# A change to a kernel

A Trainium2 kernel in Tile for eight cores. Each change is traced through the code before it is run; then its result is given, and at the end why.

## The inputs

From the reference program:

~~~python
D_MODEL = 1024
BATCH = 1
SEQ = 512
DEPTH = 2
MIX_W = 768
XATT_HEADS = 4
XATT_DH = 64
XATT_W = XATT_HEADS * XATT_DH
MEM_LEN = 256
CONV_K = 3
ML_HEADS = 6
ML_DH = MIX_W // ML_HEADS
CHUNK = 128
D_IN_CONV = 3 * MIX_W + XATT_W
D_IN_MLSTM = 4 * MIX_W + 2 * ML_HEADS + XATT_W
N_CONV = (DEPTH + 1) // 2
N_MLSTM = DEPTH // 2
N_EXPERTS = 32
N_GROUPS = 8
EXPERTS_PER_GROUP = N_EXPERTS // N_GROUPS
TOP_K = 2
D_FF = 512
MOE_BLOCK = 128
ALPHA = (2.0 * DEPTH) ** 0.25
BETA = (8.0 * DEPTH) ** -0.25
LN_EPS = 1e-5
kernel_name = "hybrid_conv_mlstm_xattn_moe_deepnorm"
_drawn_inputs = setup_float32
def setup_float32(seed: int = 0) -> dict:
    key = jax.random.key(0)
    ks = jax.random.split(key, 20)
    f32 = jnp.float32
    nrm = lambda k, s, sc: jax.random.normal(k, s, f32) * sc
    gate_i = nrm(ks[5], (N_MLSTM, ML_HEADS), 0.1)
    gate_f = jax.random.uniform(ks[6], (N_MLSTM, ML_HEADS), f32, 3.0, 6.0)
    return {
        "x": nrm(ks[0], (BATCH, SEQ, D_MODEL), 1.0),
        "mem": nrm(ks[1], (BATCH, MEM_LEN, D_MODEL), 1.0),
        "conv_w_in": nrm(ks[2], (N_CONV, D_MODEL, D_IN_CONV), D_MODEL ** -0.5),
        "conv_w": nrm(ks[3], (N_CONV, CONV_K, MIX_W), CONV_K ** -0.5),
        "mlstm_w_in": nrm(ks[4], (N_MLSTM, D_MODEL, D_IN_MLSTM), D_MODEL ** -0.5),
        "mlstm_gate_b": jnp.concatenate([gate_i, gate_f], axis=-1),
        "mlstm_norm_g": 1.0 + nrm(ks[7], (N_MLSTM, MIX_W), 0.02),
        "w_kv_mem": nrm(ks[8], (DEPTH, D_MODEL, 2 * XATT_W), D_MODEL ** -0.5),
        "w_out": nrm(ks[9], (DEPTH, MIX_W + XATT_W, D_MODEL), (MIX_W + XATT_W) ** -0.5 * BETA),
        "ln1_g": 1.0 + nrm(ks[10], (DEPTH, D_MODEL), 0.02),
        "ln1_b": nrm(ks[11], (DEPTH, D_MODEL), 0.02),
        "ln2_g": 1.0 + nrm(ks[12], (DEPTH, D_MODEL), 0.02),
        "ln2_b": nrm(ks[13], (DEPTH, D_MODEL), 0.02),
        "router_w": nrm(ks[14], (D_MODEL, N_EXPERTS), D_MODEL ** -0.5),
        "router_b": nrm(ks[15], (N_EXPERTS,), 0.01),
        "w_gate": nrm(ks[16], (DEPTH, N_EXPERTS, D_MODEL, D_FF), D_MODEL ** -0.5),
        "w_up": nrm(ks[17], (DEPTH, N_EXPERTS, D_MODEL, D_FF), D_MODEL ** -0.5),
        "w_down": nrm(ks[18], (DEPTH, N_EXPERTS, D_FF, D_MODEL), D_FF ** -0.5 * BETA),
    }
def setup_float32(seed=0):
    import zlib
    import numpy as np
    out = dict(_drawn_inputs(seed))
    spreads = {}
    factors = {'mlstm_norm_g': 3.743}
    for name, (base, spread) in spreads.items():
        noise = np.random.default_rng([zlib.crc32(name.encode()), seed]).standard_normal(out[name].shape)
        drawn = base * np.exp(spread * noise) if base else spread * noise
        out[name] = __import__('jax').numpy.asarray(drawn.astype(out[name].dtype))
    for name, factor in factors.items():
        out[name] = (out[name] * factor).astype(out[name].dtype)
    return out
def setup_inputs():
    return {k: jnp.asarray(v).astype(jnp.bfloat16) for k, v in setup_float32(0).items()}
~~~

## The kernel

This version passes the check below. Parts that the changes do not touch are left out, as marked.

~~~python
from concourse import bass, mybir
BF = mybir.dt.bfloat16
F32 = mybir.dt.float32
U32 = mybir.dt.uint32
ALU = mybir.AluOpType
ACTF = mybir.ActivationFunctionType
AX = mybir.AxisListType
ALPHA = 4.0 ** 0.25
EPS = 1e-5
GROUPS = [list(range(8))]
NEG = -1e30
def input_shard_spec():
# ... lines 13 to 18 left out
def kernel(tc, ins, outs):
# ... lines 20 to 22 left out
    V, S, G, T, SP = nc.vector, nc.scalar, nc.gpsimd, nc.tensor, nc.sync
    import contextlib
    with contextlib.ExitStack() as st, nc.allow_non_contiguous_dma(reason="head and column slices"):
        const = st.enter_context(tc.sbuf_pool(name="const", bufs=1))
        wpool = st.enter_context(tc.sbuf_pool(name="wexp", bufs=12))
        act = st.enter_context(tc.sbuf_pool(name="act", bufs=1))
        tmp = st.enter_context(tc.sbuf_pool(name="tmp", bufs=2))
        ps = st.enter_context(tc.psum_pool(name="ps", bufs=4))
        pt = st.enter_context(tc.psum_pool(name="pt", bufs=1))
        pacc = st.enter_context(tc.psum_pool(name="pacc", bufs=1))
        def mmps():
            return ps.tile([128, 512], F32, name="mm")
        xrow = act.tile([128, 4, 1024], BF, name="xrow", tag="xa8")
        xsrc = ins["x"][0].rearrange("(i p) d -> p i d", p=128)
        for i in range(4):
            (S if i % 2 else SP).dma_start(out=xrow[:, i], in_=xsrc[:, i])
        wc = act.tile([128, 8, 352], BF, name="wc", tag="wmix")
        cwi = ins["conv_w_in"][0]
        SP.dma_start(
            out=wc[:, :, 288:352],
            in_=cwi[:, bass.ds((pid // 2) * 64 + 2304, 64)].rearrange("(k p) f -> p k f", p=128),
        )
        wk = ins["w_kv_mem"]
        wkv0 = act.tile([128, 8, 96], BF, name="wkv0", tag="wif4")
        mrow = act.tile([128, 2, 1024], BF, name="mrow", tag="m4a")
        S.dma_start(out=mrow[:], in_=ins["mem"][0].rearrange("(i p) d -> p i d", p=128))
        SP.dma_start(out=wkv0[:, :, 0:64], in_=wk[0][:, bass.ds((pid // 2) * 64, 64)].rearrange("(k p) f -> p k f", p=128))
        SP.dma_start(out=wkv0[:, :, 64:96], in_=wk[0][:, bass.ds(pid * 32 + 256, 32)].rearrange("(k p) f -> p k f", p=128))
        for j in (1, 2, 0):
            SP.dma_start(
                out=wc[:, :, j * 96 : (j + 1) * 96],
                in_=cwi[:, bass.ds(pid * 96 + j * 768, 96)].rearrange("(k p) f -> p k f", p=128),
            )
        cwb = const.tile([96, 3], BF, name="cwb")
        SP.dma_start(out=cwb[:], in_=ins["conv_w"][0][:, bass.ds(pid * 96, 96)].rearrange("t p -> p t"))
        xz = const.tile([128, 512], BF, name="xz")
        for fh in range(2):
            SP.dma_start(out=xz[fh * 64 : fh * 64 + 64, :], in_=ins["x"][0][bass.ds(pid * 64, 64), fh * 512 : fh * 512 + 512])
        rwb = const.tile([128, 8, 32], BF, name="rwb")
# ... lines 62 to 76 stand in the diff
        G.memset(identf[:], 0.0)
        G.affine_select(out=identf[:], in_=identf[:], compare_op=ALU.not_equal, fill=1.0, base=0, pattern=[[-1, 128]], channel_multiplier=1)
        ident = const.tile([128, 128], BF, name="ident")
        V.tensor_copy(out=ident[:], in_=identf[:])
        ident2 = const.tile([128, 4, 64], BF, name="ident2")
        G.memset(ident2[:], 0.0)
        sumq = const.tile([128, 16], F32, name="sumq")
        V.tensor_reduce(out=sumq[:], in_=identf[:].rearrange("p (r q) -> p q r", r=8), axis=AX.X, op=ALU.add)
        for i in range(4):
            V.tensor_copy(out=ident2[:, i, 16 * i : 16 * i + 16], in_=sumq[:])
        ustrict = const.tile([128, 128], BF, name="ustrict")
        G.memset(ustrict[:], 1.0)
        G.affine_select(out=ustrict[:], in_=ustrict[:], compare_op=ALU.is_gt, fill=0.0, base=0, pattern=[[1, 128]], channel_multiplier=-1)
        onesb = const.tile([128, 128], BF, name="onesb")
# ... lines 91 to 97 stand in the diff
        V.tensor_copy(out=swapf[:, 0:64], in_=identf[:, 64:128])
        V.tensor_copy(out=swapf[:, 64:128], in_=identf[:, 0:64])
        aident = const.tile([128, 128], F32, name="aident")
        V.tensor_scalar(out=aident[:], in0=identf[:], scalar1=ALPHA, scalar2=None, op0=ALU.mult)
        iotap = const.tile([128, 64], F32, name="iotap")
        G.iota(iotap[:], pattern=[[1, 64]], base=10000, channel_multiplier=0, allow_small_or_imprecise_dtypes=True)
        thr = const.tile([128, 8], F32, name="thr")
# ... lines 105 to 114 stand in the diff
        G.memset(epsc[:], EPS)
        one1 = const.tile([1, 1], F32, name="one1")
        G.memset(one1[:], 1.0)
        hist = []
        def sync_dep(inst, on, why):
            if isinstance(on, list):
                for o in on:
                    sync_dep(inst, o, why)
                return
            tc.add_manual_dep(
                inst.ins, on.ins.name,
                mybir.DependencyInfo(mybir.DependencyClass.Sync, mybir.DependencyReason.DATA),
                reason=why,
            )
        def stream(pieces, after=None):
            for dst, src in pieces:
                i = SP.dma_start(out=dst, in_=src)
                if len(hist) >= 3:
                    sync_dep(i, hist[-3], "at most three streamed loads in flight")
                if after is not None:
                    sync_dep(i, after, "behind the exchange")
                hist.append(i)
        def expert_pieces(l):
            res, pieces = {}, []
            for e0 in (0, 2):
                for e, i in ((e0, 0), (e0, 1), (e0 + 1, 0), (e0 + 1, 1), (e0, 2), (e0 + 1, 2)):
                    t = wpool.tile([128, 4, 1024] if i == 2 else [128, 8, 512], BF, name="wx")
                    res[e, i] = t
                    src = ins[("w_gate", "w_up", "w_down")[i]][l, e].rearrange("(k p) f -> p k f", p=128)
                    n = 2 if i == 2 else 4
                    for h in range(2):
                        pieces.append((t[:, n * h : n * h + n], src[:, n * h : n * h + n]))
            return res, pieces
        def wout_pieces(l):
            t = act.tile([128, 8, 1024], BF, name="wout")
            w = ins["w_out"][l]
# ... lines 151 to 160 left out
        def transpose_block(dst, srcs, evac):
            p = pt.tile([128, 4, 128], BF, name="tr")
            for i, s in enumerate(srcs):
                T.transpose(p[:, i, :], s, ident[:])
            evac(out=dst, in_=p[:, 0 : len(srcs), :])
        def exchange(dst, src, stream=None, **kw):
            with tc.collective(replica_groups=GROUPS, shared_outs=[dst], sems=1, stream=stream) as cc:
# ... lines 168 to 177 left out
        def warm(n, after):
            p = mmps()
            for i in range(n):
                m = T.matmul(out=p[:], lhsT=ident[:], rhs=xz[:], start=True, stop=True, skip_group_check=True)
                if i == 0:
                    sync_dep(m, after, "not before the exchange")
        def layer_norm(z, g, b, name, first="b"):
            bs = tmp.tile([128, 6], F32, name="bs")
            V.bn_stats(out=bs[:], in_=z[:])
            sp = mmps()
            T.matmul(out=sp[:, 0:6], lhsT=identf[:], rhs=bs[:], start=True, stop=True)
            T.matmul(out=sp[:, 6:12], lhsT=swapf[:], rhs=bs[:], start=True, stop=True)
            mv = tmp.tile([128, 2], F32, name="mv")
            V.bn_aggr(out=mv[:], in_=sp[:, 0:12])
            ve = tmp.tile([128, 1], F32, name="ve")
            V.tensor_scalar(out=ve[:], in0=mv[:, 1:2], scalar1=EPS, scalar2=None, op0=ALU.add)
            rs = tmp.tile([128, 1], F32, name="rs")
            G.tensor_tensor(out=rs[:], in0=ve[:], in1=mhalf[:, 0:1], op=ALU.pow)
            t1 = tmp.tile([128, 512], F32, name="t1", tag="f512")
            V.scalar_tensor_tensor(out=t1[:], in0=z[:], scalar=mv[:, 0:1], in1=g[:], op0=ALU.subtract, op1=ALU.mult)
            xb = act.tile([128, 512], BF, name="xb")
            xf = None if first == "only b" else act.tile([128, 512], F32, name=name + "f", tag="xres")
            def scaled(o, lo, hi):
                return V.scalar_tensor_tensor(out=o[:, lo:hi], in0=t1[:, lo:hi], scalar=rs[:, 0:1], in1=b[:, lo:hi], op0=ALU.mult, op1=ALU.add)
            if first == "f":
                for h in (0, 256):
                    scaled(xf, h, h + 256)
                done = S.copy(out=xb[:], in_=xf[:])
            elif first == "b":
                done = scaled(xb, 0, 512)
                scaled(xf, 0, 512)
            else:
                for h in (0, 256):
                    done = scaled(xb, h, h + 256)
            return xf, xb, done
        def resid(xf, after=None):
# ... lines 214 to 218 left out
        def softmax_pT(q, kT, base, pT):
            for half in range(2):
                sc = mmps()
                for i in range(2):
                    t0 = (half * 2 + i) * 128
# ... lines 224 to 228 left out
                sm = tmp.tile([128, 2], F32, name="sm")
                p = tmp.tile([128, 2, 256], BF, name="p")
                for i in range(2):
                    S.activation(out=p[:, i], in_=sc[:, i * 256 : i * 256 + 256], func=ACTF.Exp, bias=nmx[:, i : i + 1], scale=0.125, accum_out=sm[:, i : i + 1])
                rc = tmp.tile([128, 2], F32, name="rc")
                V.reciprocal(out=rc[:], in_=sm[:])
                for i in range(2):
                    V.tensor_scalar(out=p[:, i], in0=p[:, i], scalar1=rc[:, i : i + 1], scalar2=None, op0=ALU.mult)
                tp = pt.tile([128, 4, 128], BF, name="tr")
                for m in range(2):
                    for i in range(2):
                        T.transpose(tp[:, m * 2 + i, :], p[:, i, m * 128 : m * 128 + 128], ident[:])
                V.tensor_copy(out=pT[:, :, half * 256 : half * 256 + 256], in_=tp[:].rearrange("p (m i) t -> p m (i t)", m=2))
        def out_proj(z, hall, w):
            for r in range(8):
                for fh in range(2):
                    T.matmul(out=z[fh * 64 : fh * 64 + 64, :], lhsT=hall[:, r, :], rhs=w[:, r, fh * 512 : fh * 512 + 512], start=False, stop=(r == 7), skip_group_check=True)
        def router(x1f):
            x1T = tmp.tile([128, 4, 128], F32, name="x1T", tag="f512")
            p = mmps()
            for c in range(4):
                T.transpose(p[:, c * 128 : c * 128 + 128], x1f[:, c * 128 : c * 128 + 128], identf[:])
            S.copy(out=x1T[:, 0:2].rearrange("p c t -> p (c t)"), in_=p[:, 0:256])
            V.tensor_copy(out=x1T[:, 2:4].rearrange("p c t -> p (c t)"), in_=p[:, 256:512])
            lg = mmps()
            for i, (c, fh) in enumerate((c, fh) for c in range(4) for fh in range(2)):
                T.matmul(out=lg[0:64, 0:32], lhsT=x1T[:, c, fh * 64 : fh * 64 + 64], rhs=rwf[:, fh * 4 + c, :], start=(i == 0), stop=(i == 7))
            sc = tmp.tile([64, 32], F32, name="sc")
            lgdone = S.activation(out=sc[:], in_=lg[0:64, 0:32], func=ACTF.Sigmoid)
            sel = tmp.tile([64, 8, 2, 2], F32, name="sel")
            self_ = sel[:].rearrange("p g a b -> p (g a b)")
            V.tensor_tensor(out=self_, in0=sc[:], in1=rbf[:], op=ALU.add)
            M = tmp.tile([64, 8, 2], F32, name="M")
            A = tmp.tile([64, 8, 2], F32, name="A")
            V.tensor_tensor(out=M[:], in0=sel[:, :, :, 0], in1=sel[:, :, :, 1], op=ALU.max)
            V.tensor_tensor(out=A[:], in0=sel[:, :, :, 0], in1=sel[:, :, :, 1], op=ALU.add)
            gs = tmp.tile([64, 8], F32, name="gs")
            ga = tmp.tile([64, 8], F32, name="ga")
            V.tensor_tensor(out=gs[:], in0=M[:, :, 0], in1=M[:, :, 1], op=ALU.add)
            V.tensor_tensor(out=ga[:], in0=A[:, :, 0], in1=A[:, :, 1], op=ALU.max)
            V.tensor_tensor(out=gs[:], in0=gs[:], in1=ga[:], op=ALU.max)
            mx8 = tmp.tile([64, 8], F32, name="mx8")
            ix8 = tmp.tile([64, 8], U32, name="ix8")
            V.max(out=mx8[:], in_=gs[:])
            V.max_index(out=ix8[:], in_max=mx8[:], in_values=gs[:])
            pen = tmp.tile([64, 8], F32, name="pen")
            V.tensor_tensor(out=pen[:], in0=iota[0:64, 0:8], in1=ix8[:, 0:1].to_broadcast([64, 8]), op=ALU.not_equal)
            V.scalar_tensor_tensor(
                out=sel[:].rearrange("p g a b -> p g (a b)"), in0=pen[:].unsqueeze(2).to_broadcast([64, 8, 4]), scalar=NEG,
                in1=sel[:].rearrange("p g a b -> p g (a b)"), op0=ALU.mult, op1=ALU.add,
            )
            mx8b = tmp.tile([64, 8], F32, name="mx8b")
            ix8b = tmp.tile([64, 8], U32, name="ix8b")
            V.max(out=mx8b[:], in_=self_)
            V.max_index(out=ix8b[:], in_max=mx8b[:], in_values=self_)
            oh = tmp.tile([64, 2, 32], F32, name="oh")
            V.tensor_tensor(out=oh[:], in0=iota[0:64, 0:32].unsqueeze(1).to_broadcast([64, 2, 32]), in1=ix8b[:, 0:2].unsqueeze(2).to_broadcast([64, 2, 32]), op=ALU.is_equal)
            gn = act.tile([64, 8, 2, 4], F32, name="gn")
            gdone = V.tensor_tensor(
                out=gn[:].rearrange("p g c e -> p c g e"), in0=oh[:].rearrange("p c (g e) -> p c g e", g=8),
                in1=sc[:].rearrange("p (g e) -> p g e", g=8).unsqueeze(1).to_broadcast([64, 2, 8, 4]), op=ALU.mult,
            )
            return gn, gdone, lgdone
        def moe(l, x1f, x1b, xdone, wts, ln2, pieces):
            xall = act.tile([128, 8, 512], BF, name="xall", tag="xa8")
            exchange(xall[:], x1b[:], repeat="R (g q) f -> S (R q) g f", sizes={"q": 16})
            stream(pieces[0], xdone)
            gn, gdone, lgdone = router(x1f)
            gall = act.tile([128, 4, 8], F32, name="gall")
# ... lines 298 to 304 stand in the diff
            V.tensor_scalar(out=memv, in0=g4[:], scalar1=0.0, scalar2=None, op0=ALU.is_gt)
            rp = mmps()
            T.matmul(out=rp[:, 0:16], lhsT=ustrict[:], rhs=memx[:, 12:28], start=True, stop=False)
            for s in range(1, 4):
                T.matmul(out=rp[:, 0:16], lhsT=onesb[:], rhs=memx[:, 12 - 4 * s : 28 - 4 * s], start=False, stop=(s == 3))
            for s in range(4):
                T.matmul(out=rp[:, 16:20], lhsT=onesb[:], rhs=memv[:, s], start=(s == 0), stop=(s == 3))
            rk = act.tile([128, 16], F32, name="rk")
            V.scalar_tensor_tensor(out=rk[:], in0=memx[:, 12:28], scalar=1e4, in1=rp[:, 0:16], op0=ALU.mult, op1=ALU.add)
            msc = act.tile([128, 8, 512], BF, name="msc", tag="ms8")
            rkv = rk[:].rearrange("p (s e) -> p s e", s=4)
            ghl = act.tile([128, 4, 4, 2], BF, name="ghl")
            def gates_prep():
                gsum = act.tile([128, 4], F32, name="gsum")
                V.tensor_reduce(out=gsum[:], in_=g4[:], axis=AX.X, op=ALU.add)
                V.tensor_scalar(out=gsum[:], in0=gsum[:], scalar1=1e-37, scalar2=None, op0=ALU.max)
                V.reciprocal(out=gsum[:], in_=gsum[:])
                V.tensor_tensor(out=g4[:], in0=g4[:], in1=gsum[:].unsqueeze(2).to_broadcast([128, 4, 4]), op=ALU.mult)
                V.tensor_copy(out=ghl[:, :, :, 0], in_=g4[:])
                V.tensor_tensor(out=ghl[:, :, :, 1], in0=g4[:], in1=ghl[:, :, :, 0], op=ALU.subtract)
                cm = act.tile([128, 1], F32, name="cm")
                V.tensor_reduce(out=cm[:], in_=rp[:, 16:20], axis=AX.X, op=ALU.max)
                ov = act.tile([128, 8], F32, name="ov")
                V.tensor_scalar(out=ov[:], in0=thr[:], scalar1=cm[:, 0:1], scalar2=None, op0=ALU.is_lt)
                V.tensor_reduce(out=cm[:], in_=ov[:], axis=AX.X, op=ALU.add)
# ... lines 330 to 332 left out
            def block(first, wget, after_sel=None):
                sel = act.tile([128, 4, 4, 64], BF, name="selm", tag="pT")
                for s in range(4):
                    V.tensor_tensor(out=sel[:, s], in0=iotap[:].unsqueeze(1).to_broadcast([128, 4, 64]), in1=rkv[:, s].unsqueeze(2).to_broadcast([128, 4, 64]), op=ALU.is_equal)
                selv = sel[:].rearrange("p s e t -> p s (e t)")
                xg = act.tile([128, 8, 256], BF, name="xg")
                for j in range(4):
                    xp = mmps()
                    for i in range(2):
                        k = 2 * j + i
                        fh, c = divmod(k, 4)
                        for s in range(4):
                            T.matmul(out=xp[:, i * 256 : i * 256 + 256], lhsT=xall[:, fh * 4 + s, c * 128 : c * 128 + 128], rhs=selv[:, s], start=(s == 0), stop=(s == 3))
                    (V.tensor_copy if j % 2 else S.copy)(out=xg[:, 2 * j : 2 * j + 2].rearrange("p c t -> p (c t)"), in_=xp[:])
                nb = after_sel() if after_sel else None
                gsl = act.tile([128, 2], F32, name="gsl")
                gp = mmps()
                for pr in range(2):
                    for a in range(2):
                        e = 2 * pr + a
                        for s in range(4):
                            T.matmul(out=gp[a * 64 : a * 64 + 64, pr * 2 : pr * 2 + 2], lhsT=sel[:, s, e], rhs=ghl[:, s, e], start=(s == 0), stop=(s == 3))
                V.tensor_reduce(out=gsl[:], in_=gp[:, 0:4].rearrange("p (r h) -> p r h", r=2), axis=AX.X, op=ALU.add)
                selT = act.tile([128, 2, 4, 128], BF, name="selT", tag="ut")
                for pr in range(2):
                    transpose_block(selT[:, pr], [selv[:, s, pr * 128 : pr * 128 + 128] for s in range(4)], V.tensor_copy)
                yb = act.tile([128, 2, 2, 512], BF, name="yb", tag="m4a")
                for pr in range(2):
                    hs = []
                    for a in range(2):
                        e = 2 * pr + a
                        gu = mmps()
                        for i in range(2):
                            w = wget(e, i)
                            for m in range(4):
                                for k in range(8):
                                    T.matmul(
# ... lines 370 to 377 left out
                    y = [pacc.tile([128, 512], F32, name="a1"), pacc.tile([128, 512], F32, name="a2")]
# ... lines 379 to 404 left out
            mdone = [None, None]
# ... lines 406 to 434 left out
        def col_proj(wcols, m, rhs):
            p = mmps()
            for k in range(8):
                T.matmul(out=p[0:m, :], lhsT=wcols(k), rhs=rhs(k), start=(k == 0), stop=(k == 7))
            return p
        x0 = lambda k: xT[:, k]
        hT = act.tile([128, 512], BF, name="hT")
        wout0, wo_p = wout_pieces(0)
        wts0, wx_p = expert_pieces(0)
        stream(wo_p + wx_p[:3])
        ln10 = ln_params("ln1_", 0)
        ln20 = ln_params("ln2_", 0)
        qp = col_proj(lambda k: wc[:, k, 288:352], 64, x0)
        q0 = act.tile([64, 512], BF, name="q0", tag="qT")
        qdone = S.copy(out=q0[:], in_=qp[0:64, :])
        memT = act.tile([128, 8, 256], BF, name="memT")
        for k in range(0, 8, 2):
            transpose_block(
                memT[:, k : k + 2].rearrange("p k (i t) -> p (k i) t", i=2),
                [mrow[:, i, kk * 128 : kk * 128 + 128] for kk in (k, k + 1) for i in range(2)],
                V.tensor_copy if k % 4 else S.copy,
            )
        def kv(wkv, kcols, vcols, name, after=None):
            kp = mmps()
            for k in range(8):
                m = T.matmul(out=kp[0:kcols, 0:256], lhsT=wkv[:, k, 0:kcols], rhs=memT[:, k], start=(k == 0), stop=(k == 7))
                if k == 0 and after is not None:
                    sync_dep(m, after, "in the shadow of the exchange")
            kT = act.tile([kcols, 256], BF, name="kT" + name)
            S.copy(out=kT[:], in_=kp[0:kcols, 0:256])
            v = act.tile([128, 2, vcols], BF, name="v" + name)
            vp = mmps()
            for mt in range(2):
                for k in range(8):
                    T.matmul(out=vp[:, mt * 128 : mt * 128 + vcols], lhsT=memT[:, k, mt * 128 : mt * 128 + 128], rhs=wkv[:, k, kcols : kcols + vcols], start=(k == 0), stop=(k == 7))
            for mt in range(2):
                V.tensor_copy(out=v[:, mt], in_=vp[:, mt * 128 : mt * 128 + vcols])
            return kT, v
        kT0, v0 = kv(wkv0, 64, 32, "0")
        pT = act.tile([128, 2, 512], BF, name="pT", tag="pT")
        softmax_pT(q0, kT0, 0, pT)
        cwf = const.tile([96, 3], F32, name="cwf")
        c0 = V.tensor_copy(out=cwf[:], in_=cwb[:])
        sync_dep(c0, qdone, "loaded late")
        cgp = col_proj(lambda k: wc[:, k, 96:192], 96, x0)
        cgs = tmp.tile([96, 512], F32, name="cgs", tag="f512")
        S.copy(out=cgs[:], in_=cgp[0:96, :])
        xip = col_proj(lambda k: wc[:, k, 192:288], 96, x0)
        u = act.tile([96, 514], F32, name="u", tag="ut")
        V.memset(u[:, 0:2], 0.0)
        udone = V.tensor_tensor(out=u[:, 2:514], in0=cgs[:], in1=xip[0:96, :], op=ALU.mult)
        cv = tmp.tile([96, 512], F32, name="cv", tag="f512")
        V.tensor_scalar(out=cv[:], in0=u[:, 0:512], scalar1=cwf[:, 0:1], scalar2=None, op0=ALU.mult)
        V.scalar_tensor_tensor(out=cv[:], in0=u[:, 1:513], scalar=cwf[:, 1:2], in1=cv[:], op0=ALU.mult, op1=ALU.add)
        V.scalar_tensor_tensor(out=cv[:], in0=u[:, 2:514], scalar=cwf[:, 2:3], in1=cv[:], op0=ALU.mult, op1=ALU.add)
        bgp = col_proj(lambda k: wc[:, k, 0:96], 96, x0)
        hconv = V.tensor_tensor(out=hT[0:96, :], in0=cv[:], in1=bgp[0:96, :], op=ALU.mult)
        op = mmps()
        for mt in range(2):
            T.matmul(out=op[0:32, :], lhsT=v0[:, mt], rhs=pT[:, mt], start=(mt == 0), stop=(mt == 1))
        hdone = [hconv, S.copy(out=hT[96:128, :], in_=op[0:32, :])]
        rwf = const.tile([128, 8, 32], F32, name="rwf")
        late = []
        late += [V.tensor_copy(out=rwf[:], in_=rwb[:])]
        rbf = const.tile([64, 32], F32, name="rbf")
        late += [V.tensor_copy(out=rbf[:], in_=rbb[:])]
        xzf = act.tile([128, 512], F32, name="xzf", tag="xres")
        late += [S.copy(out=xzf[:], in_=xz[:])]
        for i in late:
            sync_dep(i, udone, "loaded late")
        z = resid(xzf, hdone)
# ... lines 506 to 530 stand in the diff
            (wm[:, :, j * 128 : j * 128 + 128], mw[:, bass.ds(pid * 128 + (pid // 6) * 2316 if j == 0 else pid * 128 + j * 768, 128)].rearrange("(k p) f -> p k f", p=128))
            for j in range(4)
        ] + [
# ... lines 534 to 545 stand in the diff
        x2a = act.tile([128, 8, 512], BF, name="x2a", tag="xt8")
# ... lines 547 to 615 stand in the diff
            for i in range(4):
                for k in range(8):
                    for h in range(2):
                        T.matmul(
                            out=vp[h * 64 : h * 64 + 64, i * 128 : i * 128 + 128], lhsT=x2v[:, 2 * i + h, k % 4, k // 4, :],
# ... lines 621 to 665 stand in the diff
                if j % 2:
                    S.activation(out=hn[:, j], in_=hp[:, j], func=ACTF.Identity, scale=vv[:, j : j + 1], bias=nm[:, j : j + 1])
                else:
                    V.tensor_scalar(out=hn[:, j], in0=hp[:, j], scalar1=mv[:, j, 0:1], scalar2=vv[:, j : j + 1], op0=ALU.subtract, op1=ALU.mult)
                T.transpose(tp[:, j, :], hn[:, j], ident[:])
            for h in (0, 256):
                V.scalar_tensor_tensor(
                    out=hT1[:, h : h + 256], in0=tp[:].rearrange("p i t -> p (i t)")[:, h : h + 256], scalar=ngh[:, 0:1],
                    in1=og[:, h : h + 256], op0=ALU.mult, op1=ALU.mult,
                )
        def xattn():
            qp = col_proj(lambda k: wm[:, k, 0:128], 128, xr)
            q1 = act.tile([128, 512], BF, name="qT", tag="qT")
            S.copy(out=q1[:], in_=qp[:])
            for hd in range(2):
                pT1 = act.tile([128, 2, 512], BF, name="pT", tag="pT")
                softmax_pT(q1, kT1, hd * 64, pT1)
                op = mmps()
                for mt in range(2):
                    T.matmul(out=op[0:64, :], lhsT=v1[:, mt, hd * 64 : hd * 64 + 64], rhs=pT1[:, mt], start=(mt == 0), stop=(mt == 1))
                S.copy(out=hT1[hd * 64 : hd * 64 + 64, :], in_=op[0:64, :])
        with tc.If(pid < 6) as cmp:
            mlstm()
        with cmp.Else():
            xattn()
        hall1 = act.tile([128, 8, 64], BF, name="hall")
# ... lines 692 to 702 stand in the diff
        for h in range(2):
            for fh in range(2):
                c = fh * 512 + h * 256
                (SP if fh else S).dma_start(out=ov[:, :, c : c + 256], in_=fins[h][fh * 64 : fh * 64 + 64])
~~~

## The check

Each version is built for the chip and then run in the instruction-level simulator with its race detector on. The run must end, and the outputs must be finite and agree with the reference within bounds. A version can fail by a data race, a semaphore race, a deadlock, NaN or inf, wrong values, a read of memory that it has not written, or a refusal by the build. The simulator fills memory that was never written with NaN and refuses most reads of bytes that still belong to an earlier tile. Tile gives a tile its slot at its first write; tiles of one tag take their slots in the order in which the code first writes them, while other ready work may be reordered; a deadlock over slots is found when the kernel is built.

## Change 1, to the kernel above

~~~diff
--- before.py
+++ after.py
@@ -62,15 +62,17 @@
         SP.dma_start(out=rwb[:], in_=ins["router_w"].rearrange("(k p) e -> p k e", p=128))
         rbb = const.tile([64, 32], BF, name="rbb")
         SP.dma_start(out=rbb[:], in_=ins["router_b"].rearrange("(o e) -> o e", o=1).to_broadcast([64, 32]))
-        def ln_params(n, l):
+        def ln_params(n, l, after=None):
             r = []
             for sfx in "gb":
                 t = tmp.tile([128, 512], BF, name="ln" + sfx)
                 for fh in range(2):
-                    SP.dma_start(
+                    i = SP.dma_start(
                         out=t[fh * 64 : fh * 64 + 64, :],
                         in_=ins[n + sfx][l : l + 1, fh * 512 : fh * 512 + 512].to_broadcast([64, 512]),
                     )
+                    if after is not None:
+                        sync_dep(i, after, "behind the exchange")
                 r.append(t)
             return r
         identf = const.tile([128, 128], F32, name="identf")
@@ -91,7 +93,7 @@
         G.memset(onesb[:], 1.0)
         cmask = const.tile([128, 4, 128], BF, name="cmask")
         G.memset(cmask[:], 0.0)
-        G.affine_select(out=cmask[:], in_=cmask[:], compare_op=ALU.is_ge, fill=NEG, base=0, pattern=[[0, 4], [1, 128]], channel_multiplier=-1)
+        G.affine_select(out=cmask[:], in_=cmask[:], compare_op=ALU.is_ge, fill=-NEG, base=0, pattern=[[0, 4], [1, 128]], channel_multiplier=-1)
         iota = const.tile([128, 128], F32, name="iota")
         G.iota(iota[:], pattern=[[1, 128]], base=0, channel_multiplier=0, allow_small_or_imprecise_dtypes=True)
         swapf = const.tile([128, 128], F32, name="swapf")
@@ -105,10 +107,16 @@
         G.iota(thr[:], pattern=[[64, 8]], base=64, channel_multiplier=0, allow_small_or_imprecise_dtypes=True)
         memx = const.tile([128, 28], BF, name="memx")
         G.memset(memx[:], 0.0)
-        nsel = const.tile([4, 4, 128], F32, name="nsel")
-        V.tensor_scalar(out=nsel[:], in0=identf[0:4, 0:4].unsqueeze(2).to_broadcast([4, 4, 128]), scalar1=-1.0, scalar2=None, op0=ALU.mult)
-        su4 = const.tile([4, 4], F32, name="su4")
-        V.tensor_copy(out=su4[:], in_=ustrict[0:4, 0:4])
+        nsel = const.tile([128, 4, 128], F32, name="nsel")
+        V.tensor_copy(out=nsel[:], in_=identf[:, 0:128:32].unsqueeze(2).to_broadcast([128, 4, 128]))
+        su4 = const.tile([128, 128], F32, name="su4")
+        G.memset(su4[:], 1.0)
+        G.affine_select(out=su4[:], in_=su4[:], compare_op=ALU.is_ge, fill=0.0, base=-32, pattern=[[1, 128]], channel_multiplier=-1)
+        rm = const.tile([128, 1], F32, name="rm")
+        V.tensor_reduce(out=rm[:], in_=identf[:, 0:128:32], axis=AX.X, op=ALU.add)
+        V.tensor_scalar(out=su4[:], in0=su4[:], scalar1=rm[:, 0:1], scalar2=None, op0=ALU.mult)
+        negc = const.tile([128, 1], F32, name="negc")
+        G.memset(negc[:], NEG)
         mhalf = const.tile([128, 4], F32, name="mhalf")
         G.memset(mhalf[:], -0.5)
         epsc = const.tile([128, 1], F32, name="epsc")
@@ -298,7 +306,7 @@
             exchange(gall[:], gn[:].rearrange("p g c e -> p (g c e)"), stream="gates", rearrange="R (s q) (S e) -> S (R q) s e", sizes={"q": 16, "S": 8})
             stream(pieces[1], gdone)
             z2 = resid(x1f, lgdone)
-            warm(10, lgdone)
+            warm(6, lgdone)
             g4 = act.tile([128, 4, 4], F32, name="g4")
             V.tensor_tensor(out=g4[:], in0=gall[:, :, 0:4], in1=gall[:, :, 4:8], op=ALU.add)
             memv = memx[:, 12:28].rearrange("p (s e) -> p s e", s=4)
@@ -506,25 +514,11 @@
         hall = act.tile([128, 8, 64], BF, name="hall")
         exchange(hall[:], hT[:], rearrange="R p (S t) -> S p R t", sizes={"S": 8})
         stream(wx_p[3:7], hdone)
-        warm(6, hdone)
+        warm(2, hdone)
+        out_proj(z, hall, wout0)
+        x1f, x1b, xdone = layer_norm(z, *ln10, "x1", "f")
         h6 = pid % 6
         mw = ins["mlstm_w_in"][0]
-        wif = act.tile([128, 8, 2], BF, name="wif")
-        for i in range(2):
-            SP.dma_start(out=wif[:, :, i : i + 1], in_=mw[:, bass.ds(h6 + 3072 + 6 * i, 1)].rearrange("(k p) f -> p k f", p=128))
-        wif4 = act.tile([128, 8, 4 * 36], BF, name="wif4", tag="wif4")
-        G.memset(wif4[:], 0.0)
-        gbb = const.tile([36, 1], BF, name="gbb")
-        G.memset(gbb[:], 0.0)
-        gb = ins["mlstm_gate_b"]
-        SP.dma_start(out=gbb[0:4, :], in_=gb[:, bass.ds(h6, 1)].to_broadcast([4, 1]))
-        SP.dma_start(out=gbb[32:36, :], in_=gb[:, bass.ds(h6 + 6, 1)].to_broadcast([4, 1]))
-        gbf = const.tile([36, 1], F32, name="gbf")
-        ngb = const.tile([128, 1], BF, name="ngb")
-        SP.dma_start(out=ngb[:], in_=ins["mlstm_norm_g"][:, bass.ds(h6 * 128, 128)].rearrange("o d -> d o"))
-        ngh = const.tile([128, 1], F32, name="ngh")
-        out_proj(z, hall, wout0)
-        x1f, x1b, xdone = layer_norm(z, *ln10, "x1", "f")
         wm = act.tile([128, 8, 512], BF, name="wm", tag="wmix")
         wkv1 = act.tile([128, 8, 256], BF, name="wkv1")
         wm_p = [
@@ -534,12 +528,26 @@
             (wkv1[:, :, j * 128 : j * 128 + 128], wk[1][:, bass.ds((pid % 2) * 128 + j * 256, 128)].rearrange("(k p) f -> p k f", p=128))
             for j in range(2)
         ]
-        mdone, (x2f, x2b, xdone) = moe(0, x1f, x1b, xdone, wts0, ln20, (wx_p[7:10], wx_p[10:]))
-        stream(wm_p, mdone)
+        mdone, (x2f, x2b, xdone) = moe(0, x1f, x1b, xdone, wts0, ln20, (wx_p[7:8], wx_p[8:]))
+        small = []
+        wif = act.tile([128, 8, 2], BF, name="wif")
+        for i in range(2):
+            small.append(SP.dma_start(out=wif[:, :, i : i + 1], in_=mw[:, bass.ds(h6 + 3072 + 6 * i, 1)].rearrange("(k p) f -> p k f", p=128)))
+        wif4 = act.tile([128, 8, 64], BF, name="wif4", tag="wif4")
+        G.memset(wif4[:], 0.0)
+        gbb = const.tile([128, 2], BF, name="gbb")
+        for i in range(2):
+            small.append(SP.dma_start(out=gbb[:, i : i + 1], in_=ins["mlstm_gate_b"][:, bass.ds(h6 + 6 * i, 1)].to_broadcast([128, 1])))
+        gbf = const.tile([128, 2], F32, name="gbf")
+        ngb = const.tile([128, 1], BF, name="ngb")
+        small.append(SP.dma_start(out=ngb[:], in_=ins["mlstm_norm_g"][:, bass.ds(h6 * 128, 128)].rearrange("o d -> d o")))
+        ngh = const.tile([128, 1], F32, name="ngh")
+        for i in small:
+            sync_dep(i, mdone, "behind the exchange")
+        stream(wm_p[:3], mdone)
         wout1, wo_p = wout_pieces(1)
         wts1, wx_p = expert_pieces(1)
-        ln11 = ln_params("ln1_", 1)
-        ln21 = ln_params("ln2_", 1)
+        ln11 = ln_params("ln1_", 1, mdone)
         tdone = []
         x2T = act.tile([128, 4, 128], BF, name="x2T")
         transpose_block(x2T[:], [x2b[:, c * 128 : c * 128 + 128] for c in range(4)], lambda **kw: tdone.append(S.copy(**kw)))
@@ -547,69 +555,71 @@
         exchange(x2a[:], x2T[:].rearrange("p c t -> p (c t)"), repeat="R p n -> S p R n")
         x2v = x2a[:].rearrange("p r (c f t) -> p r c f t", c=4, f=2)
         xr = lambda k: x2v[:, :, k % 4, k // 4, :]
-        gcast = []
-        gcast.append(V.tensor_copy(out=wif4[:, :, 0:112:37], in_=wif[:, :, 0:1].to_broadcast([128, 8, 4])))
-        gcast.append(V.tensor_copy(out=wif4[:, :, 32:144:37], in_=wif[:, :, 1:2].to_broadcast([128, 8, 4])))
-        gcast.append(V.tensor_copy(out=gbf[:], in_=gbb[:]))
-        gcast.append(V.tensor_copy(out=ngh[:], in_=ngb[:]))
+        gcast = [
+            V.tensor_copy(out=wif4[:, :, 0:1], in_=wif[:, :, 0:1]),
+            V.tensor_copy(out=wif4[:, :, 32:33], in_=wif[:, :, 1:2]),
+            V.tensor_copy(out=gbf[:], in_=gbb[:]),
+            V.tensor_copy(out=ngh[:], in_=ngb[:]),
+        ]
         for i in gcast:
             sync_dep(i, tdone, "in the shadow of the exchange")
         z = resid(x2f, tdone)
         kT1, v1 = kv(wkv1, 128, 128, "1", tdone)
-        stream(wo_p + wx_p[:9], tdone)
+        ln21 = ln_params("ln2_", 1, tdone)
+        stream(wm_p[3:] + wo_p + wx_p[:8], tdone)
         hT1 = act.tile([128, 512], BF, name="hT")
         def mlstm():
             S.preload_act_table_set("natural_log_exp_and_others")
             gp = mmps()
-            n = 0
-            for i in range(4):
-                for k in range(8):
-                    T.matmul(
-                        out=gp[0:36, 0:128], lhsT=wif4[:, k, i * 36 : i * 36 + 36],
-                        rhs=x2v[:, 2 * i : 2 * i + 2, k % 4, k // 4, :], start=(n == 0), stop=(n == 31),
-                    )
-                    n += 1
-            rows = act.tile([4, 6, 128], F32, name="rows", tag="xg")
-            absf, minf, B, a, rl, mB = (rows[:, i] for i in range(6))
-            S.activation(out=absf, in_=gp[32:36, 0:128], func=ACTF.Abs, bias=gbf[32:36, :])
-            V.tensor_scalar(out=minf, in0=gp[32:36, 0:128], scalar1=gbf[32:36, :], scalar2=0.0, op0=ALU.add, op1=ALU.min)
+            for k in range(8):
+                for g in range(2):
+                    for i in range(4):
+                        T.matmul(
+                            out=gp[32 * i : 32 * i + 32, g * 128 : g * 128 + 128], lhsT=wif4[:, k, g * 32 : g * 32 + 32],
+                            rhs=x2v[:, 2 * i : 2 * i + 2, k % 4, k // 4, :], start=(k == 0), stop=(k == 7), skip_group_check=True,
+                        )
+            rows = act.tile([128, 4, 128], F32, name="rows", tag="xg")
+            absf, minf, B, a = (rows[:, i] for i in range(4))
+            S.activation(out=absf, in_=gp[:, 128:256], func=ACTF.Abs, bias=gbf[:, 1:2])
+            V.tensor_scalar(out=minf, in0=gp[:, 128:256], scalar1=gbf[:, 1:2], scalar2=0.0, op0=ALU.add, op1=ALU.min)
             S.activation(out=absf, in_=absf, func=ACTF.Exp, scale=-1.0)
             S.activation(out=absf, in_=absf, func=ACTF.Ln, bias=1.0)
             V.tensor_tensor_scan(out=B, data0=minf, data1=absf, initial=0.0, op0=ALU.add, op1=ALU.subtract)
             sm = mmps()
-            T.matmul(out=sm[0:4, 0:1], lhsT=su4[:], rhs=rows[:, 2, 127:128], start=True, stop=True)
-            off = tmp.tile([4, 2], F32, name="off")
-            V.tensor_copy(out=off[:, 0:1], in_=sm[0:4, 0:1])
+            T.matmul(out=sm[:, 0:1], lhsT=su4[:], rhs=rows[:, 2, 127:128], start=True, stop=True)
+            off = tmp.tile([128, 1], F32, name="off")
+            V.tensor_copy(out=off[:], in_=sm[:, 0:1])
             V.tensor_scalar(out=B, in0=B, scalar1=off[:, 0:1], scalar2=None, op0=ALU.add)
-            V.scalar_tensor_tensor(out=a, in0=gp[0:4, 0:128], scalar=gbf[0:4, :], in1=B, op0=ALU.add, op1=ALU.subtract)
-            T.transpose(sm[:, 8:12], a, identf[0:4, 0:4])
+            V.scalar_tensor_tensor(out=a, in0=gp[:, 0:128], scalar=gbf[:, 0:1], in1=B, op0=ALU.add, op1=ALU.subtract)
+            ab = pacc.tile([128, 512], F32, name="a1")
+            for i in range(4):
+                T.matmul(out=ab[:, i * 128 : i * 128 + 128], lhsT=nsel[:, i], rhs=a, start=True, stop=True)
+            r = act.tile([128, 512], F32, name="r", tag="ut")
+            V.tensor_tensor_scan(out=r[:], data0=ab[:], data1=negc[:].to_broadcast([128, 512]), initial=NEG, op0=ALU.max, op1=ALU.max)
+            T.transpose(sm[:, 128:256], a, identf[:])
+            T.transpose(sm[:, 256:384], B, identf[:])
             acol = act.tile([128, 4], F32, name="acol")
-            V.tensor_tensor_scan(out=rl, data0=a, data1=a, initial=NEG, op0=ALU.max, op1=ALU.max)
-            T.matmul(out=sm[0:1, 16:20], lhsT=rows[:, 4, 127:128], rhs=identf[0:4, 0:4], start=True, stop=True)
-            V.tensor_copy(out=acol[:], in_=sm[:, 8:12])
-            pm = act.tile([1, 4], F32, name="pm")
-            V.memset(pm[:], NEG)
-            bm = tmp.tile([1, 4], F32, name="bm")
-            V.tensor_copy(out=bm[:], in_=sm[0:1, 16:20])
-            V.tensor_tensor_scan(out=pm[:, 1:4], data0=bm[:, 0:3], data1=bm[:, 0:3], initial=NEG, op0=ALU.max, op1=ALU.max)
-            T.matmul(out=sm[0:4, 24:25], lhsT=pm[:], rhs=one1[:], start=True, stop=True)
-            V.tensor_copy(out=off[:, 1:2], in_=sm[0:4, 24:25])
-            V.tensor_scalar(out=rl, in0=rl, scalar1=off[:, 1:2], scalar2=None, op0=ALU.max)
-            nr = pacc.tile([128, 512], F32, name="a1")
-            for i in range(4):
-                T.matmul(out=nr[:, i * 128 : i * 128 + 128], lhsT=nsel[:, i], rhs=rl, start=True, stop=True)
-            V.tensor_tensor(out=mB, in0=rl, in1=B, op=ALU.add)
-            T.transpose(sm[:, 32:36], mB, identf[0:4, 0:4])
-            em = act.tile([128, 4], F32, name="em")
-            S.activation(out=em[:], in_=sm[:, 32:36], func=ACTF.Exp, scale=-1.0)
-            nrd = act.tile([128, 512], F32, name="nrd", tag="ut")
-            V.tensor_tensor(out=nrd[:], in0=nr[:], in1=cmask[:].rearrange("p i t -> p (i t)"), op=ALU.add)
+            S.copy(out=acol[:], in_=sm[:, 128:256:32])
+            wide = act.tile([128, 3, 512], F32, name="wide", tag="ms8")
+            og, nrd, scr = (wide[:, i] for i in range(3))
+            V.tensor_tensor(out=nrd, in0=r[:], in1=cmask[:].rearrange("p i t -> p (i t)"), op=ALU.add)
             qp = col_proj(lambda k: wm[:, k, 0:128], 128, xr)
             qT = act.tile([128, 512], BF, name="qT", tag="qT")
             S.copy(out=qT[:], in_=qp[:])
             kp = col_proj(lambda k: wm[:, k, 128:256], 128, xr)
             kT = act.tile([128, 512], BF, name="kTm")
             S.activation(out=kT[:], in_=kp[:], func=ACTF.Copy, scale=128.0 ** -0.5)
+            gtile = act.tile([128, 4, 512], BF, name="gtile", tag="m4a")
+            gts = [gtile[:, i] for i in range(4)]
+            for i in range(4):
+                t0 = i * 128
+                E = tmp.tile([128, 512], F32, name="E", tag="f512")
+                S.activation(out=E[:, t0 : t0 + 128], in_=nrd[:, t0 : t0 + 128], func=ACTF.Exp, scale=-1.0, bias=acol[:, i : i + 1])
+                if i < 3:
+                    S.activation(out=E[:, t0 + 128 : 512], in_=r[:, t0 + 128 : 512], func=ACTF.Exp, scale=-1.0, bias=acol[:, i : i + 1])
+                sp_ = mmps()
+                T.matmul(out=sp_[:, t0:512], lhsT=kT[:, t0 : t0 + 128], rhs=qT[:, t0:512], start=True, stop=True)
+                V.tensor_tensor(out=gts[i][:, t0:512], in0=E[:, t0:512], in1=sp_[:, t0:512], op=ALU.mult)
             va = act.tile([128, 4, 132], BF, name="va")
             V.memset(va[:, :, 128:129], 1.0)
             vp = mmps()
@@ -621,45 +631,39 @@
                             rhs=wm[:, k, 256:384], start=(k == 0), stop=(k == 7), skip_group_check=True,
                         )
             V.tensor_copy(out=va[:, :, 0:128], in_=vp[:].rearrange("p (i d) -> p i d", i=4))
-            gtile = act.tile([128, 4, 512], BF, name="gtile", tag="m4a")
-            gts = [gtile[:, i] for i in range(4)]
-            for i in range(4):
-                t0 = i * 128
-                E = tmp.tile([128, 512], F32, name="E", tag="f512")
-                S.activation(out=E[:, t0 : t0 + 128], in_=nrd[:, t0 : t0 + 128], func=ACTF.Exp, bias=acol[:, i : i + 1])
-                if i < 3:
-                    S.activation(out=E[:, t0 + 128 : 512], in_=nr[:, t0 + 128 : 512], func=ACTF.Exp, bias=acol[:, i : i + 1])
-                sp_ = mmps()
-                T.matmul(out=sp_[:, t0:512], lhsT=kT[:, t0 : t0 + 128], rhs=qT[:, t0:512], start=True, stop=True)
-                V.tensor_tensor(out=gts[i][:, t0:512], in0=E[:, t0:512], in1=sp_[:, t0:512], op=ALU.mult)
-            ogp = col_proj(lambda k: wm[:, k, 384:512], 128, xr)
-            og = act.tile([128, 512], F32, name="og", tag="ms8")
-            S.activation(out=og[:], in_=ogp[:], func=ACTF.Tanh, scale=0.5)
-            G.tensor_scalar(out=og[:], in0=og[:], scalar1=0.5, scalar2=0.5, op0=ALU.mult, op1=ALU.add)
+            dp = mmps()
             hp = pacc.tile([128, 4, 128], F32, name="a2")
-            dp = mmps()
             for j in range(4):
                 for i in range(j + 1):
                     g = gts[i][:, j * 128 : j * 128 + 128]
                     T.matmul(out=dp[:, j : j + 1], lhsT=g, rhs=va[:, i, 128:129], start=(i == 0), stop=(i == j))
-                    T.matmul(out=hp[:, j], lhsT=g, rhs=va[:, i, 0:128], start=(i == 0), stop=(i == j))
+                    hlast = T.matmul(out=hp[:, j], lhsT=g, rhs=va[:, i, 0:128], start=(i == 0), stop=(i == j))
+            V.tensor_tensor(
+                out=scr.rearrange("p (i t) -> p i t", i=4), in0=r[:].rearrange("p (i t) -> p i t", i=4),
+                in1=identf[:].unsqueeze(1).to_broadcast([128, 4, 128]), op=ALU.mult,
+            )
+            em = act.tile([128, 4], F32, name="em")
+            V.tensor_reduce(out=em[:], in_=scr.rearrange("p (i t) -> p i t", i=4), axis=AX.X, op=ALU.add)
+            V.tensor_tensor(out=em[:], in0=em[:], in1=sm[:, 256:384:32], op=ALU.add)
+            S.activation(out=em[:], in_=em[:], func=ACTF.Exp, scale=-1.0)
+            D = act.tile([128, 4], F32, name="rd4")
+            V.scalar_tensor_tensor(out=D[:], in0=dp[:, 0:4], scalar=-1.0, in1=em[:], op0=ALU.mult, op1=ALU.max)
+            V.tensor_tensor(out=D[:], in0=D[:], in1=dp[:, 0:4], op=ALU.max)
+            V.scalar_tensor_tensor(out=D[:], in0=D[:], scalar=EPS, in1=D[:], op0=ALU.mult, op1=ALU.mult)
             bs = act.tile([128, 4, 6], F32, name="bs4")
             mv = act.tile([128, 4, 2], F32, name="mv4")
             for j in range(4):
                 V.bn_stats(out=bs[:, j], in_=hp[:, j])
                 V.bn_aggr(out=mv[:, j], in_=bs[:, j])
-            rd = act.tile([128, 4], F32, name="rd4")
-            V.scalar_tensor_tensor(out=rd[:], in0=dp[:, 0:4], scalar=-1.0, in1=em[:], op0=ALU.mult, op1=ALU.max)
-            V.tensor_tensor(out=rd[:], in0=rd[:], in1=dp[:, 0:4], op=ALU.max)
-            V.reciprocal(out=rd[:], in_=rd[:])
             vv = act.tile([128, 4], F32, name="vv4")
-            V.tensor_tensor(out=vv[:], in0=mv[:, :, 1], in1=rd[:], op=ALU.mult)
-            V.tensor_tensor(out=vv[:], in0=vv[:], in1=rd[:], op=ALU.mult)
-            V.tensor_scalar(out=vv[:], in0=vv[:], scalar1=EPS, scalar2=None, op0=ALU.add)
+            V.tensor_tensor(out=vv[:], in0=mv[:, :, 1], in1=D[:], op=ALU.add)
             G.tensor_tensor(out=vv[:], in0=vv[:], in1=mhalf[:], op=ALU.pow)
-            V.tensor_tensor(out=vv[:], in0=vv[:], in1=rd[:], op=ALU.mult)
             nm = act.tile([128, 4], F32, name="nm4")
             V.scalar_tensor_tensor(out=nm[:], in0=mv[:, :, 0], scalar=-1.0, in1=vv[:], op0=ALU.mult, op1=ALU.mult)
+            ogp = col_proj(lambda k: wm[:, k, 384:512], 128, xr)
+            S.activation(out=og, in_=ogp[:], func=ACTF.Tanh, scale=0.5)
+            G.tensor_scalar(out=og, in0=og, scalar1=0.5, scalar2=0.5, op0=ALU.mult, op1=ALU.add)
+            warm(6, hlast)
             hn = act.tile([128, 4, 128], BF, name="hn", tag="vT")
             tp = pt.tile([128, 4, 128], BF, name="tr")
             for j in range(4):
@@ -692,11 +696,11 @@
         hprobe = tmp.tile([128, 1], BF, name="hprobe")
         hdone = V.tensor_copy(out=hprobe[:], in_=hT1[:, 511:512])
         exchange(hall1[:], hT1[:], rearrange="R p (S t) -> S p R t", sizes={"S": 8})
-        stream(wx_p[9:13], hdone)
-        warm(5, hdone)
+        stream(wx_p[8:12], hdone)
+        warm(3, hdone)
         out_proj(z, hall1, wout1)
         x1f, x1b, xdone = layer_norm(z, *ln11, "x1", "f")
-        _, (x2f, x2b, xdone) = moe(1, x1f, x1b, xdone, wts1, ln21, (wx_p[13:15], wx_p[15:]))
+        _, (x2f, x2b, xdone) = moe(1, x1f, x1b, xdone, wts1, ln21, ([], wx_p[12:]))
         fins = [act.tile([128, 8, 256], BF, name="fin%d" % h, tag=("xa8", "ms8")[h]) for h in range(2)]
         exchange2([f[:] for f in fins], [x2b[:, 0:256], x2b[:, 256:512]], repeat="R p f -> S p R f")
         ov = out[0].rearrange("(r j) f -> j r f", r=8)
~~~

### Trace

1. Hunks in order.
 - `ln_params` gains `after` and a manual edge per load; tags `lng`/`lnb` in `tmp`, two slots each.
 - `cmask` fill becomes +1e30.
 - `nsel` becomes [128,4,128], `su4` [128,128]; `rm` and `negc` are new constants.
 - `warm(10, …)` becomes `warm(6, …)`.
 - `wif`, `wif4`, `gbb`, `ngb` and their loads move from before the first `out_proj` to after `moe(0)`, with new shapes [128,8,64] and [128,2].
 - Layer 0 expert pieces are re-cut as `[7:8]` and `[8:]`; `stream(wm_p, mdone)` becomes `stream(wm_p[:3], mdone)`; `ln11` waits on `mdone`.
 - `ln21` moves after `kv`; `stream(wm_p[3:] + wo_p + wx_p[:8], tdone)` follows it.
 - `mlstm` is rewritten over 128 rows: `gp`, `rows`, `sm`, `ab`, `r`, `wide`, `D`.
 - Layer 1 pieces are re-cut as `[8:12]`, `[]`, `[12:]`.

2. `ln_params` slots. Writes come in the order ln10, ln20, ln11, ln21. Two slots per tag mean ln11 reuses ln10's slot and ln21 reuses ln20's. ln10's reader is the first `layer_norm`, before `moe(0)`; ln20's is inside `moe(0)`. `mdone` and `tdone` both precede the new loads' consumers. No cycle appears.

3. Mask sign. `nrd = r + cmask`, then `Exp` with `scale=-1.0` and `bias=acol`. Kept entries have t - s >= 0 and cmask 0; the rest have +1e30, so exp(-1e30) gives 0. The old form added -1e30 to a negated r. The flip matches the new sign.

4. Constants. `identf[:, 0:128:32]` selects columns 0, 32, 64, 96, so `nsel[p,i,:]` is 1 only at p = 32i, and `ab` row-broadcasts a[32i]. `su4` keeps 1 where m - p - 32 >= 0; times `rm` only p in {0,32,64,96} remain. For m = 64 that is p = 0 and 32, the two earlier blocks. Right. The filler rows of `a` are finite: `wif4` is zeroed by `G.memset(wif4[:], 0.0)` and `gbb` is broadcast to 128 partitions, so 0 times filler is 0.

5. Piece counts. Twelve weight tiles in two halves make 24 pieces. Layer 0: 0-2, 3-6, 7, 8-23. Layer 1: 0-7, 8-11, none, 12-23. All are loaded. `stream([], …)` loops zero times.

6. The `wm_p` split. The list is `wm` for j in range(4), then `] + [`, then `wkv1` for j in range(2): six entries. `wm_p[:3]` is wm columns 0-383. `wm_p[3:]` is wm j=3, wkv1 j=0, wkv1 j=1.
 Question: who writes `wkv1` before its first read? The new order is:
 `stream(wm_p[:3], mdone)` … `kT1, v1 = kv(wkv1, 128, 128, "1", tdone)` … `ln21 = ln_params("ln2_", 1, tdone)` … `stream(wm_p[3:] + wo_p + wx_p[:8], tdone)`.
 `kv` reads `wkv[:, k, 0:kcols]` as lhsT at k = 0 (columns 0-127 of chunk 0), at k = 4, and through k = 7, then `wkv[:, k, 128:256]` for `vp`. No printed line before that call writes any byte of `wkv1`; its only two writers are pieces 4 and 5, traced after the matmuls.

7. Could the scheduler put the loads ahead? Dependencies follow the access history in program order, so a later DMA into `wkv1` is a write after the reads and waits for the matmuls. Reordering would have to break that order. `tdone` gates both sides and orders nothing between them. `wkv1` has its own tag in `act` with no earlier tenant, and a tile takes its slot at its first write, which here follows its first read. The read therefore meets a tile never written, on every core and every schedule. In the earlier code all of `wm_p` was streamed before `kv`, so the fault belongs to this diff.

8. Gate matmuls. `gp[32*i : 32*i+32, g*128 : …]` loops k, then g, then i, with `start=(k == 0)`. At k = 0, g = 0, i = 0 the start clears quadrant 0 of the bank and sets bits of columns 0-127. At k = 0, g = 1, i = 0 the start names columns 128-255 of the same bank and quadrant. The Trainium skill's PSUM page says such a start clears the written bits of the whole 2 KiB bank over the quadrants written. So at k = 1, g = 0 the bits are clear and the matmul overwrites: the k = 0 product is lost for the input gate in all four quadrants. k = 2 to 7 add normally. g = 1 stays whole, because no start follows it. `skip_group_check=True` removes an objection. The input gate would then sum 7 of 8 chunks: a second, finite fault, met later.

9. Other interleavings. `vp` finishes each column group i before the next, and h = 0,1 lie in different quadrants. `dp` and `hp` are different tiles and their groups close per j. `sm` holds single-matmul groups, and transposes into it accumulate nothing. These close.

10. The scan and normaliser. `r` is the running max over all 512 of `ab`; `negc` is a NEG floor. `em` picks r's diagonal through `identf`, and adds `sm[:, 256:384:32]`, the transposed B, so exp(-(r+B)) is the old em. `D` becomes EPS·D², and (var + EPS·D²)^-0.5 equals the old rd·(var·rd² + EPS)^-0.5. Each Vector instruction has at most one PSUM tensor input: `ab` alone, `dp` with `em`, `sm` with `em`. Legal.

11. Shared tags. `wide` is 6 KiB in `ms8`, whose `msc` is 8 KiB; `rows` is 2 KiB in `xg`, whose tile is 4 KiB; `r` is 2 KiB in `ut`. `wif4` shrinks from 2304 to 1024 bytes, beneath `wkv0`'s 1536. No growth matters. `small` loads wait on `mdone`, and the `gcast` copies read them afterwards in program order.

12. Weighing. Step 6 is certain and comes first, as the `kv` matmuls read `wkv1` in the second exchange's shadow, before `mlstm` begins. Step 8 is certain too, but is reached afterwards. NaN could be its visible form in simulation, yet the first thing met is the unwritten read itself. The forecast is a read of memory never written, at `kv(wkv1, …)`.

Verdict before the run: it reads memory that it has not written, or goes out of bounds (chance of passing: 2 in 100).

### Result

The version read memory that it had not written, or went out of bounds.

~~~text
concourse.bass_interp.WorkerFailure: Worker process crashed during simulation: 1 (exit code 1), 2 (exit code 1), 3 (exit code 1), 4 (exit code 1), 5 (exit code 1), 6 (exit code 1), 7 (exit code 1), 8 (exit code 1)
Worker 1 raised RuntimeError: Attempt to read data for sbuf tensor wkv1_490 (id: 84) accessed memory that's uninitialized
(The other workers' errors are in this exception's `raised`, and on stderr.)
~~~

## Trying a fix

Step 6 found it: worker 1's message names wkv1_490 (id 84), which `kv` reads before pieces 4 and 5 fill it. Both belong in the `mdone` stream; piece 3 can stay late. Step 8's start flags in `gp` are mended too, with `g` outermost.

~~~diff
--- before.py
+++ after.py
@@ -545,5 +545,5 @@
         for i in small:
             sync_dep(i, mdone, "behind the exchange")
-        stream(wm_p[:3], mdone)
+        stream(wm_p[:3] + wm_p[4:], mdone)
         wout1, wo_p = wout_pieces(1)
         wts1, wx_p = expert_pieces(1)
@@ -567,11 +567,11 @@
         kT1, v1 = kv(wkv1, 128, 128, "1", tdone)
         ln21 = ln_params("ln2_", 1, tdone)
-        stream(wm_p[3:] + wo_p + wx_p[:8], tdone)
+        stream(wm_p[3:4] + wo_p + wx_p[:8], tdone)
         hT1 = act.tile([128, 512], BF, name="hT")
         def mlstm():
             S.preload_act_table_set("natural_log_exp_and_others")
             gp = mmps()
-            for k in range(8):
-                for g in range(2):
+            for g in range(2):
+                for k in range(8):
                     for i in range(4):
                         T.matmul(
~~~

Six pieces are still streamed once each: 0, 1, 2, 4, 5, then 3, whose columns 384 to 511 only the output gate reads. With `g` outermost, each quadrant's input-gate sum is complete before the next start clears its bits. No tile grows. The remaining risk is `sm`, which holds one of four `mm` slots until `em`, and the rewritten `mlstm`, whose arithmetic the run has not reached. Both look sound, so a pass is likely. Chance of passing: 85 in 100.

The patched version passed the check.

The pass confirms that `wkv1` is filled before `kv` reads it; the patched version was not run on a chip. The patch cures the fault. It gives up the late issue of the two `wkv1` loads, which again wait on `mdone`, while piece 3 stays late. Calling `kv` after the late `stream` would be another place to mend. The gate-loop hunk was not tested alone, so the run does not prove it necessary.

## Why change 1 failed

Tile's dependencies follow program order: a load traced after a read waits for that read and cannot supply it. Before the change `stream(wm_p, mdone)` stood ahead of `kv`, so the read depended on both loads. A chip would be harmed too: the cores with `pid` 6 and 7 would use `kT1` and `v1` computed from whatever bytes the slot held.

The trace in hindsight. The forecast was right; step 6 decided it by listing the six entries of `wm_p` and finding both `wkv1` writers after `kv`. The run bears out step 7 as well: the loads did not move ahead.

Step 10 holds: the line computes `(D*EPS)*D`, which is EPS·D². Step 12 miscounts in "the second exchange's shadow": the exchange of `x2T` that `tdone` belongs to comes after those of `hT`, `x1b` and `gn`, so it is at least the fourth. The order of the read and the loads does not depend on that count. Step 12 also says that NaN could be the visible form of step 8's fault; a lost k = 0 product leaves the gate sum finite, as step 8 itself says. Step 8's lost k = 0 product follows from the PSUM page; no run reached it. The patched version does not have that fault.

To carry over. When a list of loads is split and part of it is issued later, list which buffer each entry fills and check that every reader's call still comes after its load in program order.
